# A change to a kernel

A Trainium2 kernel in Tile. Each change is traced through the code before it is run; then its result is given, and at the end why.

## The inputs

From the reference program:

~~~python
D_MODEL = 2048
BATCH = 1
SEQ = 256
DEPTH = 1
N_META = 16
N_HEADS = 8
N_KV_HEADS = 2
HEAD_DIM = 128
ATTN_WIDTH = N_HEADS * HEAD_DIM
KV_WIDTH = N_KV_HEADS * HEAD_DIM
N_IDX_HEADS = 16
IDX_DIM = 64
TOPK_MAX = 256
CONV_WIDTH = D_MODEL // 2
CONV_K = 3
D_FF = 5632
ROPE_THETA = 500000.0
ROT_DIV = 4
Q_BLOCK = 128
EPS = 1e-6
kernel_name = "hybrid_dsa_shortconv_macaron_block"
SPLITS = [ATTN_WIDTH, KV_WIDTH, KV_WIDTH, N_IDX_HEADS * IDX_DIM, IDX_DIM, N_IDX_HEADS,
          CONV_WIDTH, CONV_WIDTH, CONV_WIDTH, D_MODEL, D_MODEL]
IN_COLS = int(sum(SPLITS))
SPLIT_POINTS = [int(v) for v in np.cumsum(SPLITS)[:-1]]
_drawn_inputs = setup_inputs
def setup_inputs(seed: int = 0) -> dict:
    key = jax.random.key(seed)
    ks = jax.random.split(key, 20)
    f32 = jnp.float32
    def w(k, shape, fan_in):
        return jax.random.normal(k, shape, f32) * (fan_in ** -0.5)
    def gain(k, shape):
        return 1.0 + 0.02 * jax.random.normal(k, shape, f32)
    L = DEPTH
    return {
        "x": jax.random.normal(ks[0], (BATCH, SEQ, D_MODEL), f32),
        "meta_tokens": jax.random.normal(ks[1], (N_META, D_MODEL), f32),
        "ffn1_norm_g": gain(ks[2], (L, D_MODEL)),
        "ffn1_w_gate": w(ks[3], (L, D_MODEL, D_FF), D_MODEL),
        "ffn1_w_up": w(ks[4], (L, D_MODEL, D_FF), D_MODEL),
        "ffn1_w_down": w(ks[5], (L, D_FF, D_MODEL), D_FF),
        "mix_norm_g": gain(ks[6], (L, D_MODEL)),
        "w_in": w(ks[7], (L, D_MODEL, IN_COLS), D_MODEL),
        "q_norm_g": gain(ks[8], (L, HEAD_DIM)),
        "k_norm_g": gain(ks[9], (L, HEAD_DIM)),
        "conv_w": w(ks[10], (L, CONV_K, CONV_WIDTH), CONV_K),
        "conv_b": 0.01 * jax.random.normal(ks[11], (L, CONV_WIDTH), f32),
        "w_attn_branch": w(ks[12], (L, ATTN_WIDTH, D_MODEL), ATTN_WIDTH),
        "w_conv_branch": w(ks[13], (L, CONV_WIDTH, D_MODEL), CONV_WIDTH),
        "w_out": w(ks[14], (L, D_MODEL, D_MODEL), D_MODEL),
        "ffn2_norm_g": gain(ks[15], (L, D_MODEL)),
        "ffn2_w_gate": w(ks[16], (L, D_MODEL, D_FF), D_MODEL),
        "ffn2_w_up": w(ks[17], (L, D_MODEL, D_FF), D_MODEL),
        "ffn2_w_down": w(ks[18], (L, D_FF, D_MODEL), D_FF),
    }
def setup_inputs(seed=0):
    import zlib
    import numpy as np
    out = dict(_drawn_inputs(seed))
    spreads = {}
    factors = {'ffn1_norm_g': 4.243,
     'q_norm_g': 84.061,
     'k_norm_g': 27.85,
     'conv_b': 48.138,
     'ffn2_norm_g': 7.819}
    for name, (base, spread) in spreads.items():
        noise = np.random.default_rng([zlib.crc32(name.encode()), seed]).standard_normal(out[name].shape)
        drawn = base * np.exp(spread * noise) if base else spread * noise
        out[name] = __import__('jax').numpy.asarray(drawn.astype(out[name].dtype))
    for name, factor in factors.items():
        out[name] = (out[name] * factor).astype(out[name].dtype)
    return out
~~~

## The kernel

This version passes the check below. Parts that the changes do not touch are left out, as marked.

~~~python
from contextlib import ExitStack
import numpy as np
import concourse.bass as bass
import concourse.tile as tile
from concourse import mybir
from concourse._compat import with_exitstack
F32 = mybir.dt.float32
F32R = mybir.dt.float32r
AF = mybir.ActivationFunctionType
ALU = mybir.AluOpType
AX = mybir.AxisListType
P = 128
D = 2048
KD = D // P
FF = 5632
NF = FF // P
FHALF = NF // 2
GROUPS = 6, 5
SEQ = 256
META = 16
T = META + SEQ
H = 8
G = 2
HD = 128
HI = 16
DI = 64
CW = 1024
KC = CW // P
TOPK = 64
EPS = 1e-6
THETA = 500000.0
NEG = -3.0e38
GONE = -3.4e38
GONE_CUT = -3.2e38
SCALE = HD ** -0.5
TT = [(0, META), (META, P), (META + P, P)]
KT = [(0, P), (P, P), (2 * P, META)]
TAIL = P - META
SEEN = [META, META + P, T]
SIDE = [None, slice(0, META + P), slice(META + P, META + P + T)]
BOTH = META + P + T
NKW = DI + HI
SMALL = 3 * KD + 3 * KC + KC + 2 * HD
ROPE = 2 * 16 + 2 * 8
MM_BUFS = 4
RAW_BUFS = 3
SPLIT_BUFS = 4
AHEAD = 3
MORE = 0
MORE_RAW = 1
WARM = 4, 4, 1
LINE = 64
PITCH = 5 * LINE
LATER = LINE - META
SUB = 1024
HALF = 512
# ... lines 57 to 62 stand in the diff
JOBS_EVERY = 5
JOBS = 46
MID_JOBS = 10
MID_FROM = 3
MID_EVERY = 5
LATE_FROM = 4
LATE_EVERY = 6
DOWN_MIXED = {6: (6, 8, 9, 10), 5: (5, 6, 7)}
RAW = 2048
LAG = dict(
    spread=(0, 0, 1, 1), gather=(0, 0, 0), silu=(1, 1), times=(1,), turn=(1, 1), move=4, hi=(28, 33),
    lo=(28, 33), last_times=(1,), last_turn=(5, 5, 8, 10), last_split=12, half=(3, 3), drain=(2, 4, 3),
    act_combos=(4, 12, 19, 32), factors=(7, 10, 12), out=(1, 1, 5, 17), act_split=(9, 14, 25, 33),
# ... lines 76 to 89 stand in the diff
class Stream:
    def __init__(self, nc, raw_pool, split_pool):
        self.nc, self.raw_pool, self.split_pool = nc, raw_pool, split_pool
        self.loads, self.subs = [], []
        self.raw, self.ready = {}, {}
        self.n_loaded = self.n_split = self.at = 0
        self.blocks, self.waiting, self.steps = [], [], []
        self.first = []
        self.kept, self.done = 0, set()
        self.more, self.turn, self.ahead = [], 0, AHEAD
        self.more_raw, self.n_raw = [], 0
    def add(self, src, n, width, cuts=()):
        per = min(SUB // width, SUB // P)
        g = len(self.loads)
        self.loads.append((src, n * width, cuts))
        at = [0, *cuts, n] if cuts else [*range(0, n, per), n]
        for a, b in zip(at, at[1:]):
            view = lambda a=a, b=b: self.raw[g][:, a * width : b * width]
            self.subs.append((view, b - a, width, (g,) if b == n else ()))
    def add_part(self, name, src, made=None):
        def load(x):
            self.loads.append((x, x.shape[1], ()))
            return len(self.loads) - 1
        if name in "0A":
            self.own = load(src if name == "0" else src[:, HALF:]), name == "A" and load(made)
        g = self.own[name in "CD"]
        a, b = {"0": (0, 2), "1": (2, 4), "A": (0, 2), "B": (2, 3), "C": (0, 2), "D": (2, 4)}[name]
        self.subs.append((lambda: self.raw[g][:, a * HALF : b * HALF], b - a, HALF, (g,) if name in "1BD" else ()))
    def load_one(self, between=(), queues=()):
        src, n, cuts = self.loads[self.n_loaded]
        self.n_raw = (self.n_raw + 1) % (RAW_BUFS + len(self.more_raw))
        raw = self.more_raw[0] if self.more_raw and not self.n_raw else self.raw_pool.tile([P, RAW], F32, name="raw")
        at = [0, *(c * P for c in cuts), n]
        for a, b in zip(at, at[1:]):
            (queues.pop(0) if queues else self.nc.sync).dma_start(raw[:, a:b], src[:, a:b])
            if between:
                between.pop(0)()
        self.raw[self.n_loaded] = raw
        self.n_loaded += 1
    def load(self, upto, between=(), queues=()):
        between, queues = list(between), list(queues)
        while self.n_loaded < upto:
            self.load_one(between, queues)
    def fill(self):
        while self.n_loaded < min(len(self.loads), self.kept + RAW_BUFS + len(self.more_raw)):
            self.load_one()
    def split(self, upto):
        nc = self.nc
        while self.n_split < min(upto, len(self.subs)):
            view, kk, width, done = self.subs[self.n_split]
            self.fill()
            raw = view()
            n = kk * width
            hi, lo = self.place()
            nc.scalar.activation(hi[:, :n], raw, AF.Copy)
            nc.vector.tensor_sub(lo[:, :n], raw, hi[:, :n].bitcast(F32))
            self.ready[self.n_split] = [
                (hi[:, i * width : (i + 1) * width], lo[:, i * width : (i + 1) * width]) for i in range(kk)
            ]
            self.n_split += 1
            self.done.update(done)
            while self.kept in self.done:
                self.kept += 1
            self.fill()
    def place(self):
        if self.more:
            self.turn = (self.turn + 1) % (SPLIT_BUFS + len(self.more))
            if self.turn < len(self.more):
                return self.more[self.turn]
        return [self.split_pool.tile([P, SUB], F32R, name=n) for n in ("whi", "wlo")]
    def put(self, fn, slot):
        (self.waiting if slot % 2 else self.first).append((self.at + slot // 2, fn))
    def later(self, fn, lag=1, least=0):
        self.waiting.append((max(self.at + lag - 1, least), fn))
    def early(self, fn, lag=1, least=0):
        self.first.append((max(self.at + lag - 1, least), fn))
    def run(self, queue, upto):
        due = sorted((w for w in queue if w[0] <= upto), key=lambda w: w[0])
        queue[:] = [w for w in queue if w[0] > upto]
        for _, fn in due:
            fn()
    def next(self):
        if not self.blocks:
            self.run(self.first, self.at)
            if self.steps:
                self.steps.pop(0)()
            self.split(self.at + 1 + self.ahead)
            self.run(self.waiting, self.at)
            self.blocks = self.ready.pop(self.at)
            self.at += 1
        return self.blocks.pop(0)
    def rest(self):
        out, self.blocks = self.blocks, []
        return out
    def flush(self):
        while self.first or self.waiting:
            at = min(w[0] for w in self.first + self.waiting)
            self.run(self.first, at)
            self.run(self.waiting, at)
@with_exitstack
def tile_decoder_layer(
    ctx: ExitStack,
    tc: tile.TileContext,
    h_in: bass.AP,
    small_in: bass.AP,
    rope_in: bass.AP,
    cbias_in: bass.AP,
    ident_in: bass.AP,
    wgu1: bass.AP,
    wd1: bass.AP,
    wk: bass.AP,
    wkw: bass.AP,
    wv: bass.AP,
    wqi: bass.AP,
    wq: bass.AP,
    wcv: bass.AP,
    wgc: bass.AP,
    wga: bass.AP,
    wo: bass.AP,
    wgu2: bass.AP,
    wd2: bass.AP,
    out: bass.AP,
):
    nc = tc.nc
    const = ctx.enter_context(tc.tile_pool(name="const", bufs=1))
    raw_pool = ctx.enter_context(tc.tile_pool(name="rawp", bufs=RAW_BUFS))
    split_pool = ctx.enter_context(tc.tile_pool(name="splitp", bufs=SPLIT_BUFS))
    tmp = ctx.enter_context(tc.tile_pool(name="tmp", bufs=2))
    psum = ctx.enter_context(tc.tile_pool(name="psum", bufs=MM_BUFS, space=bass.MemoryType.PSUM))
    ctx.enter_context(tc.manual_schedule())
    st = Stream(nc, raw_pool, split_pool)
    def chunks(src, i0, i1, width=P):
        for i in range(i0, i1):
            st.add(src[i], RAW // width, width)
    st.add(wgu1[0], RAW // P, P, (4, 8, 12))
    st.add(wgu1[1], RAW // P, P, (4, 8))
    for c in range(2):
        chunks(wgu1, max(2, c * 2 * FHALF), (c + 1) * 2 * FHALF)
        chunks(wd1, c * FHALF, (c + 1) * FHALF)
    chunks(wk, 0, G)
    st.add(wkw, KD, NKW)
    chunks(wv, 0, G)
    chunks(wqi, 0, 8, 512)
    chunks(wq, 0, 8, 512)
    chunks(wcv, 0, 3 * KC)
    chunks(wgc, 0, KD * 3 // 2, 512)
    chunks(wga, 0, KD * 3 // 2, 512)
    chunks(wo, 0, KD, 512)
    gu = down = 0
    made = []
# ... lines 240 to 256 stand in the diff
    first = const.tile([P, KD + KD * T], F32, name="first")
    h = first[:, KD:].rearrange("p (k t) -> p k t", t=T)
    ht = [
        first[:, KD + 4 * T * i :][:, :1024].rearrange("p (j c) -> p j c", j=2) for i in (3, 0, 1, 2)
    ]
    act = const.tile([P, KD, 2, PITCH], F32R, name="act")
    few = const.tile([P, 4, T], F32, name="few")
    ssq, R, R2 = [few[:, 0], few[:, 1]], few[:, 2], few[:, 3]
    rcol = const.tile([P, 3, 32], F32, name="rcol")
    sums = const.tile([P, 4, 2], F32, name="sums")
    small = const.tile([P, SMALL], F32, name="small")
    rope = const.tile([P, 3, ROPE], F32, name="rope")
    cbias = const.tile([P, BOTH], F32, name="cbias")
    ident = const.tile([P, P], F32, name="ident")
    ones = const.tile([P, P], F32, name="ones")
    const.tile([P, 88], F32, name="fill")
    tmp.tile([P, 48], F32, name="fill", bufs=1)
    nc.gpsimd.memset(ones, 1.0)
    def nothing():
        pass
    def load_h(k0, k1):
        a, b = KD + k0 * T if k0 else 0, KD + k1 * T
        return lambda: nc.sync.dma_start(first[:, a:b], h_in[:, a:b])
    load_h(0, 1)()
    st.load(
        3,
        [load_h(1, 2), load_h(2, 4), nothing, load_h(4, 6), nothing, load_h(6, 10), nothing, load_h(10, 16)],
        [nc.scalar, nc.scalar],
    )
    nc.scalar.activation(rcol[:, 0, :6], ones[:, :6], AF.Copy)
    def tables():
        nc.sync.dma_start(small, small_in)
        nc.sync.dma_start(ident, ident_in)
        nc.sync.dma_start(rope, rope_in)
        nc.sync.dma_start(cbias, cbias_in)
    st.later(tables, 16)
    o = 3 * KD
    gains = [first[:, :KD]] + [small[:, i * KD : (i + 1) * KD] for i in (1, 2)]
    cw = small[:, o : o + 3 * KC].rearrange("p (c k) -> p c k", k=3)
    cb = small[:, o + 3 * KC : o + 4 * KC]
    gq = small[:, o + 4 * KC : o + 4 * KC + HD]
    gk = small[:, o + 4 * KC + HD : o + 4 * KC + 2 * HD]
    def mm_tile(name="mm"):
        return psum.tile([P, 512], F32, name=name, tag="mm")
    def aux_tile(name="aux"):
        return psum.tile([P, 2, 512], F32, name=name, tag="aux", bufs=2)
    warm = mm_tile("warm")
    for n in WARM:
        nc.tensor.matmul(
            warm[:, : n * P].rearrange("p (a t) -> p a t", t=P),
            ones, ones[:, None, :].to_broadcast([P, n, P]), start=True, stop=True,
        )
    def mac(ps, whi, wlo, xhi, xlo, first, last):
        nc.tensor.matmul(ps, whi, xhi, start=first, stop=False)
        nc.tensor.matmul(ps, whi, xlo, start=False, stop=False)
        nc.tensor.matmul(ps, wlo, xhi, start=False, stop=last)
    def fmajor(ps, xhi, xlo, n):
        for k in range(n):
            whi, wlo = st.next()
            mac(ps, whi, wlo, xhi(k), xlo(k), k == 0, k == n - 1)
    def pair(ps, whi, wlo, x, first, last):
        nc.tensor.matmul(ps.rearrange("p (a t) -> p a t", a=2), whi, x, start=first, stop=False)
        nc.tensor.matmul(ps[:, :SEQ], wlo, x[:, 0, :], start=False, stop=last)
    def paired(ps, x, n):
        for k in range(n):
            whi, wlo = st.next()
            pair(ps, whi, wlo, x(k), k == 0, k == n - 1)
    def tokens(ps_of, x, n):
        k = 0
        while k < n:
            blocks = [st.next()] + st.rest()
            for j, ps in ps_of.items():
                for i, (whi, wlo) in enumerate(blocks):
                    xhi, xlo = x(k + i, j, 0), x(k + i, j, 1)
                    nc.tensor.matmul(ps, xhi, whi, start=k + i == 0, stop=False)
                    nc.tensor.matmul(ps, xhi, wlo, start=False, stop=False)
                    nc.tensor.matmul(ps, xlo, whi, start=False, stop=k + i == n - 1)
            k += len(blocks)
    def trio(ps, x, w, first, last):
# ... lines 336 to 350 stand in the diff
            else:
                s1, s2, s3, s4 = (lambda part, q=q, i=i: mixed[i](q, part) for q in range(4))
                p1, p2, p3, p4 = (m[1], of(k, 1)), (c[1, 0], of(k + 1, 1)), (c[1, 1], s4), (c[2, 0], of(k + 1, 2))
# ... lines 354 to 360 stand in the diff
        for unit, last in plan:
            blocks = blocks + [st.next()] + st.rest()
            for ps, xx, b in unit:
                trio(ps, xx, blocks[b], id(ps) not in flat[:at], id(ps) not in flat[at + 1 :])
                at += 1
            blocks = [] if unit else blocks
            if last:
                after_mixed()
    def act_tokens(k, j, part):
        t0, n = TT[j]
        return act[:, k, part, LATER + t0 : LATER + t0 + n]
    def joined(out, ps):
        u = tmp.tile([P, T], F32, name="u", tag="sq")[:, :SEQ]
        nc.scalar.activation(u, ps[:, SEQ:], AF.Copy)
        nc.vector.tensor_add(out, ps[:, :SEQ], u)
    def add_to(x, ps, scale, pairs):
        n = x.shape[1]
        nc.vector.scalar_tensor_tensor(x, ps[:, :n], scale, x, op0=ALU.mult, op1=ALU.add)
        if pairs:
            u = tmp.tile([P, T], F32, name="u", tag="sq")[:, :SEQ]
            nc.scalar.activation(u, ps[:, SEQ:], AF.Copy, scale=scale)
            nc.vector.tensor_add(x, x, u)
    def split_into(hi, lo, src):
        nc.scalar.activation(hi, src, AF.Copy)
        nc.vector.tensor_sub(lo, src, hi.bitcast(F32))
    def parts(at):
        return (lambda k, c0=0, c1=T: act[:, k, 0, at + c0 : at + c1]), (
            lambda k, c0=0, c1=T: act[:, k, 1, at + c0 : at + c1]
        )
    def next_act(d, gain, c0, at, by_vector=False):
        x = h[:, d, c0:]
        g = gain[:, d : d + 1]
        hi, lo = (f(d, c0) for f in parts(at))
        if by_vector:
            nc.vector.tensor_scalar(hi, x, g, None, op0=ALU.mult)
        else:
            nc.scalar.activation(hi, x, AF.Copy, scale=g)
        nc.vector.scalar_tensor_tensor(lo, x, g, hi.bitcast(F32), op0=ALU.mult, op1=ALU.subtract)
    def square(d, c0):
        x = h[:, d, c0:]
        to = ssq[d % 2][:, c0:]
        sq = to if d < 2 else tmp.tile([P, T], F32, name="sq")[:, c0:]
        nc.scalar.activation(sq, x, AF.Square)
        if d > 1:
            nc.vector.tensor_add(to, to, sq)
    def rsqrt(dst, src, shape, scale, view=lambda x: x):
        n, m = shape
        v, y, z = (view(tmp.tile([P, T], F32, name=f"rs_{i}", bufs=1)[:n, :m]) for i in "vyz")
        def root():
            nc.vector.tensor_scalar(v, src, scale, EPS, op0=ALU.mult, op1=ALU.add)
            nc.scalar.activation(z, v, AF.Sqrt)
        def inverse():
            nc.vector.reciprocal(y, z)
            nc.vector.tensor_mul(z, y, y)
            nc.vector.tensor_mul(z, z, v)
            nc.vector.tensor_scalar(z, z, -0.5, 1.5, op0=ALU.mult, op1=ALU.add)
            nc.vector.tensor_mul(dst, y, z)
        return root, inverse
    def turned(dst, src, rows, cols):
        nc.vector.transpose(dst[rows * 32 : rows * 32 + 32], src[cols * 32 : cols * 32 + 32])
    def norm(row, lag, cols=False):
        box = {}
        def two(x):
            return x.rearrange("p (a t) -> p a t", a=2)
        def total():
            nc.vector.tensor_add(ssq[0], ssq[0], ssq[1])
        def across():
            for i in range(2):
                nc.tensor.matmul(row[:, i], ones, two(ssq[0])[:, i], start=True, stop=True)
            box[0] = rsqrt(two(R), row, (P, T), 1.0 / D, two)
        def inverse():
            box[0][1]()
# ... lines 433 to 450 left out
    def job(place, src, to, at, every, touch):
        box = {}
        def load():
# ... lines 454 to 456 left out
            nc.gpsimd.dma_start(box["x"], src)
        def sums(n):
            b12, b11, b22, b21 = (box["x"][:, i * HALF : (i + 1) * HALF] for i in range(4))
            to, a, b, op = (
                (b22, b22, b12, "sub"), (b12, b12, b11, "sub"), (b11, b22, b11, "add"), (b21, b21, b11, "sub")
            )[n]
            getattr(nc.vector, f"tensor_{op}")(to, a, b)
# ... lines 464 to 466 left out
        st.later(lambda: nc.gpsimd.dma_start(to, box["x"]), 1, at + every + 4)
    def ffn_features():
        n = T
        xhi, xlo = parts(LATER)
        with tc.tile_pool(name="ffn1", bufs=2, reuse_waits="tile") as fp:
# ... lines 472 to 483 left out
            for i, (src, to) in enumerate(made[:JOBS]):
                job(
                    lambda: fp.tile([P, RAW], F32, name="made", bufs=3), src, to,
# ... lines 487 to 534 left out
    def ffn_tokens():
        with ExitStack() as pools:
# ... lines 537 to 539 left out
            order_of = [*FIRST_MIXED, *(i for i in MIXED if i not in FIRST_MIXED)]
# ... lines 541 to 543 left out
            def known(key, x):
                assert key in written, key
                return x
            mixed = {
                i: lambda q, part, i=i: known(i, kept[i][q - 1][:, part] if q else halves[:, 2 * i, part, 1])
                for i in MIXED
# ... lines 550 to 553 left out
            st.more_raw = [fp.tile([P, RAW], F32, name="raws") for _ in range(MORE_RAW)]
# ... lines 555 to 564 left out
            def put(fns, slots):
                for fn, slot in zip(fns, slots, strict=True):
                    st.put(fn, slot)
            def combos(x, i, parts, key):
# ... lines 569 to 580 left out
                for part in parts:
                    n = part.shape[1]
                    out += halves_of(part[:, :, 0], part[:, :, 1], z[:, q : q + n])
# ... lines 584 to 607 left out
            def down_sum(g, n, i):
                def of(q, part):
                    if not q:
                        return known((g, i), middle[:, 2 * i, part, 1])
                    x = homes(g, n)
                    return known((g, i), x[q - 1][:, 0, part] if len(x) == 3 else x[0][:, q - 1, part])
# ... lines 614 to 617 left out
            root, inverse = rsqrt(rcol[:, 0, :2], sums[:, 0], (P, 2), 1.0 / D)
# ... lines 619 to 622 left out
            put((add_up, root, lambda: (inverse(), nc.scalar.activation(rcol[:, 1, :2], rcol[:, 0, :2], AF.Copy, scale=0.5), written.add("rcol"))), LAG["factors"])
            ends = u[:, 0::3]
            def spread(m):
                add = nc.vector.tensor_add
                return (
                    lambda: nc.scalar.activation(u[:, 1], m[1], AF.Copy),
                    lambda: add(u[:, 0], m[6], u[:, 1]),
                    lambda: add(u[:, 2], m[7], u[:, 0]),
                    lambda: add(ends, m[5][:, None, :].to_broadcast([P, 2, 512]), u[:, 0::2]),
                )
# ... lines 633 to 642 left out
            def silu():
                s = gate_of()
                return [
                    lambda j=j: nc.scalar.activation(s[:, j - 1], s[:, j - 1], AF.Silu, scale=known("rcol", rcol[:, 0, j - 1 : j]))
                    for j in (1, 2)
                ]
            def times():
                s = gate_of()
                return [lambda: nc.vector.tensor_mul(s, ends, s)]
            def turn_gated(box):
                s = gate_of()
                def one(j):
                    if j == 0:
                        box["x"] = fp.tile([P, 4, 2, P], F32, name="mt")
                    turn_block(box["x"], s, j)
                return [lambda j=j: one(j) for j in range(2)]
            def split_blocks(to, box):
                out = []
                for j in range(2):
                    x = lambda j=j: box["x"][:, :, j].rearrange("p r (f b) -> p f r b", f=4)
                    hi, lo = (to[:, :, i, j * P : (j + 1) * P].rearrange("p f (r b) -> p f r b", r=4) for i in range(2))
                    out += [
                        lambda x=x, hi=hi: nc.scalar.activation(hi, x(), AF.Copy),
                        lambda x=x, hi=hi, lo=lo: nc.vector.tensor_sub(lo, x(), hi.bitcast(F32)),
                    ]
                return out[::2], out[1::2]
            def split_last(to, m, f, g):
                split_into(to[:, :, 0], to[:, :, 1], m)
                written.update({("mid", g, f, 0), ("mid", g, f, 1)})
            turns = [0]
            def banks():
                sides = []
                for _ in range(2):
                    one, two = mm_tile("one"), mm_tile("two")
                    sides.append((aux_tile("three"), one, two))
                x, one, two = sides[turns[0] % 2]
                c = {(1, 0): x[:, 0], (2, 0): x[:, 1], (1, 1): one, (2, 1): two}
                y, six, seven = sides[1 - turns[0] % 2]
                turns[0] += 1
                return x, c, {1: y[:, 0], 5: y[:, 1], 6: six, 7: seven}
            def out_columns(d, j):
                queue = nc.gpsimd if st.n_loaded < len(st.loads) else (nc.sync, nc.scalar)[j - 1]
                queue.dma_start(out[j - 1, :, d * 512 : (d + 1) * 512], ht[d][:, j - 1])
            def half_to(to, x, j):
                scale = known("rcol", rcol[:, 1, j - 1 : j])
                nc.vector.scalar_tensor_tensor(to, x, scale, to, op0=ALU.mult, op1=ALU.add)
            def halves_to(to, x):
                for j in (1, 2):
                    half_to(to[:, j - 1], x[:, j - 1], j)
            def gather_down(d, x, c, last):
                if not last:
                    return [lambda: halves_to(ht[d], x)] + [
                        lambda j=j: half_to(ht[d + 1][:, j - 1], c[j, 1], j) for j in (1, 2)
                    ]
                def one(j, q):
                    half_to(ht[d + q][:, j - 1], c[j, q], j)
                    out_columns(d + q, j)
                return [lambda j=j, q=q: one(j, q) for j in (1, 2) for q in (0, 1)]
            def fifth(q, part):
                return known("fifth", below[:, 0, q - 1, part] if q else below[:, 1, 0, part])
            def put_last(i, slots, base):
                fns = act_combos(i)
                for fn, at in zip(fns, 5 * (slots[0],) + 8 * (slots[1],), strict=True):
                    (st.waiting if at % 2 else st.first).append((base + at // 2, fn))
            for g, n in enumerate(GROUPS):
                for f in range(n):
                    box = {}
                    x, c, m = banks()
                    if f == g == 0:
                        for i, *slots in zip(order_of, LAG["act_combos"], LAG["act_split"]):
                            if i in order_of[3:]:
                                st.put(lambda i=i, slots=slots, base=st.at: put_last(i, slots, base), LAG["factors"][-1] + 1)
                            else:
                                put(act_combos(i), 5 * (slots[0],) + 4 * (slots[1],))
                    now = {i: mixed[i] for i in (MIXED if f or g else FIRST_MIXED)}
                    if (g, f) in FIVE:
                        now[FIFTH] = fifth
                    if (g, f) == (g, 1 - g) and any(at[0] == g for at in FIVE):
# ... lines 721 to 727 stand in the diff
                    if f < n - 1:
                        put(times(), LAG["times"])
                        put(turn_gated(box), LAG["turn"])
                        st.put(lambda box=box: move_blocks(box["x"]), LAG["move"])
                        his, los = split_blocks(to, box)
                        for j in range(2):
                            st.put(his[j], LAG["hi"][j])
                            st.put(lambda lo=los[j], f=f, g=g, j=j: (lo(), written.add(("mid", g, f, j))), LAG["lo"][j])
                    else:
                        put(times(), LAG["last_times"])
                        def turn(r, box=box):
                            if r == 0:
                                box["m"] = fp.tile([P, 4, SEQ], F32, name="mt")
                            turn_columns(box["m"], gate_of(), r)
                        put([lambda r=r: turn(r) for r in range(4)], LAG["last_turn"])
                        st.put(lambda to=to, box=box, f=f, g=g: split_last(to, box["m"], f, g), LAG["last_split"])
                def middle_tokens(k, j, part, g=g):
                    return known(("mid", g, k // 4, j - 1), mid[:, k, part, (j - 1) * P : j * P])
                for q, (i, *slots) in enumerate(zip(DOWN_MIXED[n], LAG["below"], LAG["below_split"])):
                    fns = down_combos(g, q, i)
                    first = fns[0]
                    fns[0] = lambda first=first, i=i, g=g: ([known(("mid", g, i // 2, j), 0) for j in range(2)], first())
                    put(fns, 5 * (slots[0],) + (len(fns) - 5) * (slots[1],))
                for d in (0, 2):
                    x, c, m = banks()
                    every = (*DOWN_MIXED[n], *LAST_MORE)
                    now = {i: down_sum(g, every.index(i), i) for i in down_mixed(g, d)}
                    if g and d:
                        for i, *slots in zip(LAST_MORE, LAG["late_below"], LAG["late_split"]):
                            put(down_combos(g, every.index(i), i), 5 * (slots[0],) + 4 * (slots[1],))
# ... lines 758 to 764 stand in the diff
    def features(u):
        for d in ks[u]:
            next_act(d, gains[0], 0, LATER, d == 0)
    for u in range(len(ks)):
        if u <= AHEAD:
            features(u)
            st.split(u + 1)
        else:
            st.early(lambda u=u: features(u), u - AHEAD + 1)
    for d in range(KD):
        st.later(lambda d=d: square(d, 0), 5 + d * 7 // KD)
    ffn_features()
    late = {}
    with ExitStack() as mix:
        a_hi, a_lo = parts(LATER)
        mp = mix.enter_context(tc.tile_pool(name="mix", bufs=1, reuse_waits="tile"))
        small_pool = mix.enter_context(ExitStack())
        mw = small_pool.enter_context(tc.tile_pool(name="mixw", bufs=2, reuse_waits="tile"))
        zz = [mp.tile([P, 1024], F32, name=f"zz{j}", tag=f"zz{j}") for j in range(2)]
        qiT = mp.tile([P, 8, SEQ], F32, name="qiT", tag="tA")
        late_tiles = {}
# ... lines 786 to 793 stand in the diff
        nc.gpsimd.memset(vt[2], 0.0)
        keys = mp.tile([P, 3 * (META + T) + BOTH], F32, name="keys", tag="keys")
        kall = keys[:, : 3 * (META + T)].rearrange("p (g t) -> p g t", g=3)
        acc = keys[:, 3 * (META + T) :]
        zk = [mp.tile([P, G * HD + (NKW if j else HD)], F32, name=f"zk{j}") for j in range(3)]
        steps = st.steps
        def squares(ss, z, nh):
            for i in range(nh):
                junk = mw.tile([P, HD], F32, name="junk", bufs=1)[: z.shape[0]]
                nc.scalar.activation(junk, z[:, i, :], AF.Square, accum_out=ss[:, i : i + 1])
        def scaled(z, rr, nh, gain):
            for i in range(nh):
                nc.scalar.activation(z[:, i, :], z[:, i, :], AF.Copy, scale=rr[:, i : i + 1])
            nc.vector.tensor_mul(z, z, gain[:, None, :].to_broadcast([z.shape[0], nh, HD]))
        def rotation(z, j, rows, nh, half, at):
            cs = rope[:rows, j, at : at + half][:, None, :].to_broadcast([rows, nh, half])
            sn = rope[:rows, j, at + half : at + 2 * half][:, None, :].to_broadcast([rows, nh, half])
            x1, x2 = z[:, :, :half], z[:, :, half : 2 * half]
            t = mw.tile([P, 4, P], F32, name="rot", tag="rot", bufs=1)
            w = [t[:rows, i, : nh * half].rearrange("p (h d) -> p h d", d=half) for i in range(4)]
            def products():
                nc.vector.tensor_mul(w[0], x1, cs)
                nc.vector.tensor_mul(w[1], x2, sn)
                nc.vector.tensor_mul(w[2], x2, cs)
                nc.vector.tensor_mul(w[3], x1, sn)
            def sums():
                nc.vector.tensor_sub(x1, w[0], w[1])
                nc.vector.tensor_add(x2, w[2], w[3])
            return products, sums
        def rotate(*args):
            for fn in rotation(*args):
                fn()
        def take(dst, ps, j):
            n = TT[j][1]
            nc.scalar.activation(dst[:n], ps, AF.Copy, scale=rcol[:n, j, :1])
        ps = aux_tile("norm")
        norm(ps[:, 0, :T].rearrange("p (a t) -> p a t", a=2), 2, True)
        zf = {}
        def soft_tile(name):
            return mw.tile([P, 2, BOTH], F32, name=name, tag="soft")
        def visit(*fns):
            return lambda: [fn() for fn in fns]
        def keep(i, ps, rows):
            if i % 3 == 0:
                zf[i // 3] = soft_tile("zf").rearrange("p a t -> p (a t)")[:, : 3 * T].rearrange("p (i t) -> p i t", i=3)
            to = zf[i // 3][:rows, i % 3, :]
            if i < 3:
                nc.scalar.activation(to, ps[:rows, :T], AF.Copy)
            else:
                nc.vector.tensor_mul(to, ps[:, :T], R)
        for i, rows in enumerate((HD, HD, NKW, HD, HD)):
            ps = mm_tile("pkv")
            fmajor(ps[:rows, :T], a_hi, a_lo, KD)
            st.later(lambda i=i, ps=ps, rows=rows: keep(i, ps, rows))
        def kv_turn(j):
            px = aux_tile("pkv")
            for i, rows in enumerate((HD, HD, NKW, HD, HD)):
                c = (i % 3) * HD
                t0 = (TT[j], KT[j - 1])[i // 3][0]
                nc.tensor.transpose(
                    px[:, i // 3, c : c + rows], zf[i // 3][:rows, i % 3, t0 : t0 + P], ident[:rows, :rows]
                )
            st.later(
                lambda: (
                    take(zk[j], px[:, 0, : G * HD + NKW], j),
                    nc.scalar.activation(vt[j - 1], px[:, 1, : G * HD], AF.Copy),
                )
            )
        def few_turn():
            for q in range(4):
                n = 3 if q < DI // 32 else 2
                to = zk[0].rearrange("p (i c b) -> p c i b", c=4, b=32)[:, q, :n]
                turned(to, zf[0][:, :n, :32], 0, q)
                to = vt[2].rearrange("p (i c b) -> p c i b", c=4, b=32)[:, q]
                turned(to, zf[1][:, :G, T - 32 :], 0, q)
# ... lines 869 to 873 left out
        hss = mp.tile([P, 16], F32, name="hss")
        hrr = mp.tile([P, 16], F32, name="hrr")
# ... lines 876 to 896 left out
        def k_turn(j):
# ... lines 898 to 901 left out
            def after():
# ... lines 903 to 907 left out
            st.later(after)
# ... lines 909 to 917 left out
        for i in range(2):
            pi = {j: mm_tile(f"pi{j}") for j in (1, 2)}
            tokens(pi, act_tokens, KD)
# ... lines 921 to 944 left out
        def index(p, lag):
# ... lines 946 to 955 left out
            def after():
# ... lines 957 to 966 left out
            st.later(after, lag)
# ... lines 968 to 972 left out
        def mask():
# ... lines 974 to 976 left out
            for to, at, n in ((0, 0, c), (c, c + SEQ, META), (c + META, c, SEQ)):
                nc.vector.tensor_tensor(
                    acc[:, to : to + n], a[:, at : at + n], cbias[:, at : at + n], op=ALU.min
                )
        pw, pT = {}, {}
        def scores(p, lag):
# ... lines 983 to 994 left out
            def after():
# ... lines 996 to 1017 left out
            st.later(after, lag)
        def p_turn(p):
# ... lines 1020 to 1026 left out
            def after():
                tx = mp.tile([P, 2, 2, SEQ], F32, name=f"pTx{p}", tag=f"zz{p % 2}")
# ... lines 1029 to 1036 left out
            st.later(after)
        def values(p0):
            px = aux_tile("ppv")
            for i in range(2):
# ... lines 1041 to 1048 left out
                to = ys[:, 2 * p : 2 * p + 2]
                st.later(lambda to=to, ph=ph: split_into(to[:, :, 0, :], to[:, :, 1, :], ph), 1 + i)
        def place_q():
            late_tiles["qT"] = mp.tile([P, H, SEQ], F32, name="qT", tag="tB")
# ... lines 1053 to 1078 left out
        for i in range(2):
            pq = {j: mm_tile(f"pq{j}") for j in (1, 2)}
            tokens(pq, act_tokens, KD)
# ... lines 1082 to 1107 left out
        def conv_b(c, pb, y):
# ... lines 1109 to 1111 left out
            if c % 4 == 0:
                cs.append(mp.tile([P, KC // 2, 2, SEQ], F32R, name=f"cs{c // 4}", tag=f"c{c // 4}"))
            to = cs[c // 4][:, c % 4]
            split_into(to[:, 0, :], to[:, 1, :], y)
# ... lines 1116 to 1127 left out
        while steps:
# ... lines 1129 to 1131 left out
        def jobs_pool():
            small_pool.close()
            jobs.append(mix.enter_context(tc.tile_pool(name="jobs", bufs=2, reuse_waits="tile")))
        st.later(jobs_pool, 3)
        for i, (src, to) in enumerate(made[JOBS + MID_JOBS :]):
            job(
                lambda: jobs[0].tile([P, RAW], F32, name="made", bufs=2), src, to,
                st.at + LATE_FROM + i * LATE_EVERY, LATE_EVERY, i < 2,
            )
        m = [mp.tile([P, 2, 2, 512], F32, name=f"m{i}", tag=t) for i, t in enumerate(("tA", "tB"))]
        ms = {}
        def gate(pgt):
            sg = mp.tile([P, 2, 512], F32, name="sg", tag="vts")
# ... lines 1145 to 1150 left out
        places = [("c0",), ("c1",), ("zz0", "zz1"), ("tA",)]
        def attn_merge(g, pbr, sg):
# ... lines 1153 to 1155 left out
            mt = mp.tile([P, 4, SEQ], F32, name="mt", tag="keys")
# ... lines 1157 to 1160 left out
        def to_ms(g, mt):
            tags = places[g]
            n = 4 // len(tags)
            for i, tag in enumerate(tags):
                t = mp.tile([P, n, 2, SEQ], F32R, name=f"ms{4 * g + n * i}", tag=tag)
                split_into(t[:, :, 0], t[:, :, 1], mt[:, n * i : n * (i + 1)])
                ms.update({4 * g + n * i + k: t[:, k] for k in range(n)})
        def conv_out(k, j, part):
            return cs[k // 4][:, k % 4, part, (j - 1) * P : j * P]
        def attn_out(k, j, part):
            return ys[:, k, part, (j - 1) * P : j * P]
        spare = mp.tile([P, 2, 512], F32, name="spare", tag="zz0")
        def turn_h(g, r, q):
            src = h[:, 4 * g : 4 * g + 4, META:].rearrange("p f (j r b) -> p r j f b", j=2, r=4)[:, r]
            dst = (ht[g] if g else spare).rearrange("p j (f q b) -> p q j f b", f=4, q=4)[:, q]
            turned(dst, src, r, q)
        for g in range(4):
            for r in range(4):
                for q in (0, 2):
                    steps.append(lambda g=g, r=r, q=q: (turn_h(g, r, q), turn_h(g, r, q + 1)))
        steps.append(lambda: nc.scalar.activation(ht[0], spare, AF.Copy))
        for branch, merge in ((conv_out, conv_merge), (attn_out, attn_merge)):
            for g in range(4):
                box = {}
                pgt = {j: mm_tile(f"pgt{j}") for j in (1, 2)}
                tokens(pgt, act_tokens, KD)
# ... lines 1187 to 1196 left out
        late["junk"] = lambda: mp.tile([P, 512], F32, name="junk", tag="vts")
        late["x"] = lambda: mp.tile([P, 4, 2, P], F32, name="mx", tag="keys")
# ... lines 1199 to 1217 left out
        for g in range(4):
            box = {}
            po = {j: mm_tile(f"po{j}") for j in (1, 2)}
            tokens(po, lambda k, j, part: ms[k][:, part, (j - 1) * P : j * P], KD)
            st.put(lambda g=g, po=po, box=box: add_out(g, po, box), LAG["out"][0])
            st.put(lambda g=g, box=box: turn_out(g, box), LAG["out"][1])
            st.put(lambda box=box: move_blocks(box["x"]), LAG["out"][2])
            st.put(lambda g=g, box=box: to_act(g, box["x"]), LAG["out"][3])
# ... lines 1226 to 1233 left out
def _chunks(tiles):
    flat = np.ascontiguousarray(tiles.transpose(1, 0, 2)).reshape(P, -1, RAW)
# ... lines 1236 to 1243 left out
def _quads(a, b):
    k = a.shape[1] // 512
    a, b = (x.reshape(P, k // 2, 2, 512).transpose(1, 0, 2, 3) for x in (a, b))
    return np.stack([b[:, :, 0], a[:, :, 0], b[:, :, 1], a[:, :, 1]], 2).reshape(-1, P, RAW)
# ... lines 1248 to 1272 left out
def _layout(x, meta_tokens, ffn1_norm_g, ffn1_w_gate, ffn1_w_up, ffn1_w_down, mix_norm_g, w_in, q_norm_g,
# ... lines 1274 to 1296 left out
    widths = [H * HD, G * HD, G * HD, HI * DI, DI, HI, CW, CW, CW, D, D]
    at = np.concatenate([[0], np.cumsum(widths)])
# ... lines 1299 to 1309 left out
def kernel(**inputs):
# ... lines 1311 to 1315 left out
    for name in _INS:
        x = np.ascontiguousarray(laid[name])
        arrays[f"in_{name}_dram"] = x
        args.append(nc.dram_tensor(f"in_{name}_dram", x.shape, mybir.dt.from_np(x.dtype), kind="ExternalInput").ap())
    args.append(nc.dram_tensor("out_0_dram", (SEQ // P, P, D), F32, kind="ExternalOutput").ap())
# ... lines 1321 to 1324 left out
    return got.reshape(1, SEQ, D)
~~~

## The check

Each version is built for the chip and then run in the instruction-level simulator with its race detector on. The run must end, and the outputs must be finite and agree with the reference within bounds. A version can fail by a data race, a semaphore race, a deadlock, NaN or inf, wrong values, a read of memory that it has not written, or a refusal by the build. The simulator fills memory that was never written with NaN and refuses most reads of bytes that still belong to an earlier tile. Tile gives a tile its slot at its first write; tiles of one tag take their slots in the order in which the code first writes them, while other ready work may be reordered; a deadlock over slots is found when the kernel is built. The race detector takes semaphore waits and drains, with what follows from them, as order. Queue order serves between TensorE's matmuls and transposes, except in the row-tile case below; on another engine it does not order a compute instruction's write after an earlier compute instruction's read, whatever the distance. It also counts as data races, when nothing orders them, two engines on one PSUM bank and 32-partition quadrant, reads included; two matmuls from different row tiles of one tiling mode into one bank and quadrant; and two Pool instructions in which different Q7 cores both read or both write the same 16 partitions, the cores being counted from each operand's start partition. A wait on an engine's compute instruction covers its earlier compute instructions. Most reads of SBUF or PSUM bytes last written under another tensor's name are refused, padding included.

## Change 1, to the kernel above

~~~diff
--- before.py
+++ after.py
@@ -57,6 +57,7 @@
 MIXED = 1, 3, 5, 6
 FIRST_MIXED = 5,
 FIFTH = 4
+CHUNKS = 0, 1, 3, 2, 4, 5, 6, 7
 FIVE = (*((0, f) for f in range(1, GROUPS[0])), *((1, f) for f in range(GROUPS[1])))
 LAST_MORE = 3, 4
 JOBS_FROM = 24
@@ -76,14 +77,13 @@
     below=(12, 17, 22, 30, 34), below_split=(15, 20, 30, 34, 35), fifth=(5, 5, 7, 7, 9, 11, 11, 13, 13), late_below=(0, 5),
     late_split=(0, 6),
 )
-def order(n, mixed):
-    out, i = [], 0
-    while i < n:
+def order(chunks, mixed):
+    out = []
+    for i in chunks:
         if i not in mixed:
             out += [(i, "0"), (i, "1")]
         else:
             out += [(i, x) for x in "ABCD"]
-        i += 1
     return out
 def down_mixed(g, d):
     return sorted((*DOWN_MIXED[GROUPS[g]], *(LAST_MORE if g and d else ())))
@@ -240,17 +240,17 @@
     scratch = ctx.enter_context(tc.tile_pool(name="scratch", bufs=1, space=bass.MemoryType.DRAM))
     for g, n in enumerate(GROUPS):
         for f in range(n):
-            now = sorted((*MIXED, *(FIFTH,) * ((g, f) in FIVE))) if gu else FIRST_MIXED
+            now = [i for i in CHUNKS if i in MIXED or (i == FIFTH and (g, f) in FIVE)] if gu else FIRST_MIXED
             sums = {i: scratch.tile([P, RAW], F32, name=f"made{gu + i}") for i in now}
             made += [(wgu2[gu + i], x) for i, x in sums.items()]
-            for i, name in order(8, now):
+            for i, name in order(CHUNKS, now):
                 st.add_part(name, wgu2[gu + i], sums.get(i))
             gu += 8
         for d in (0, 2):
             now = down_mixed(g, d)
             sums = {i: scratch.tile([P, RAW], F32, name=f"sums{down + i}") for i in now}
             made += [(wd2[down + i], x) for i, x in sums.items()]
-            for i, name in order(2 * n, now):
+            for i, name in order(range(2 * n), now):
                 st.add_part(name, wd2[down + i], sums.get(i))
             down += 2 * n
     const.tile([P, 16], F32, name="lead")
@@ -336,15 +336,16 @@
         nc.tensor.matmul(ps, x(0), w[0], start=first, stop=False)
         nc.tensor.matmul(ps, x(0), w[1], start=False, stop=False)
         nc.tensor.matmul(ps, x(1), w[0], start=False, stop=last)
-    def quads(c, m, x, mixed, n, after_mixed, tail=False):
+    def quads(c, m, x, mixed, chunks, after_mixed, tail=False):
         def of(k, j):
             return lambda part: x(k, j, part)
         plan, joined = [], []
-        for i, name in order(n, mixed):
+        last_mixed = [i for i in chunks if i in mixed][-1]
+        for i, name in order(chunks, mixed):
             k = 2 * i
             if name in "01":
                 unit = [(c[j, q], of(k + int(name), j), 1 - q) for j in (1, 2) for q in (1, 0)]
-                if tail and i == n - 1:
+                if tail and i == chunks[-1]:
                     unit = [] if name == "0" else [
                         (c[j, q], of(k + u, j), 2 * u + 1 - q) for j in (1, 2) for q in range(2) for u in range(2)
                     ]
@@ -354,7 +355,7 @@
                 p5, p6, p7 = (m[5], s1), (m[6], s2), (m[7], s3)
                 unit = dict(A=(p1, p3), B=(p2,), C=(p5, p6), D=(p7, p4))
                 unit = [(*p, b) for b, p in enumerate(unit[name])]
-            plan.append((unit, i == max(mixed) and name == "D"))
+            plan.append((unit, i == last_mixed and name == "D"))
         flat = [id(p[0]) for unit, _ in plan for p in unit]
         at = 0
         blocks = []
@@ -721,7 +722,7 @@
                         written.discard("fifth")
                         fns = combos(halves, FIFTH, [below[:, 1, :1], below[:, 0]], "fifth")
                         put(fns, LAG["fifth"])
-                    quads(c, m, lambda k, j, part: known(("act", k // 4), act_tokens(k, j, part)), now, 8, lambda m=m: put(spread(m), LAG["spread"]))
+                    quads(c, m, lambda k, j, part: known(("act", k // 4), act_tokens(k, j, part)), now, CHUNKS, lambda m=m: put(spread(m), LAG["spread"]))
                     put(gather(x, c), LAG["gather"])
                     put(silu(), LAG["silu"])
                     to = mid[:, 4 * f : 4 * f + 4]
@@ -758,7 +759,7 @@
                     def after(m=m, d=d):
                         put(spread(m), LAG["spread"])
                         put([lambda q=q: halves_to(ht[d + q], ends if q else u[:, 1:3]) for q in range(2)], LAG["half"])
-                    quads(c, m, middle_tokens, now, 2 * n, after, g and d)
+                    quads(c, m, middle_tokens, now, range(2 * n), after, g and d)
                     put(gather_down(d, x, c, g == 1), LAG["drain"] if not g else 4 * (0,))
             st.flush()
     ks = [(k,) for k in range(6)] + [(k, k + 1) for k in range(6, KD, 2)]
@@ -786,8 +787,8 @@
         ys = mp.tile([P, H, 2, SEQ], F32R, name="ys")
         for i, (src, to) in enumerate(made[JOBS : JOBS + MID_JOBS]):
             job(
-                lambda i=i: mp.tile([P, RAW], F32, name="made", tag=("c1", "tB")[i % 2]), src, to,
-                st.at + MID_FROM + i * MID_EVERY, MID_EVERY, i < 2,
+                lambda i=i: mp.tile([P, RAW], F32, name="made", tag=("tB", "c1")[i % 2 if i < 8 else 1]), src, to,
+                st.at + MID_FROM + (i + max(i - 7, 0)) * MID_EVERY, MID_EVERY, i < 2,
             )
         vts = mp.tile([P, 4, G * HD], F32, name="vts", tag="vts")
         vt = [vts[:, j] for j in range(3)]
~~~

### Trace

1. Hunks in order.
 - The constants gain `CHUNKS = 0, 1, 3, 2, 4, 5, 6, 7`.
 - `order` walks a given sequence instead of counting to `n`.
 - The registration loop uses `CHUNKS` for `wgu2` and `range(2 * n)` for `wd2`. It touches the `made` list, the scratch tiles and `st.subs`.
 - `quads` takes `chunks`. Its tail test uses `chunks[-1]`, and the after-mixed test uses `last_mixed`. It touches PSUM tiles `c` and `m`.
 - The two callers pass `CHUNKS` and `range(2 * n)`.
 - The mid jobs swap tags `c1` and `tB`. Jobs 8 and 9 both take `c1`, at later times. They touch pool `mp`.

2. Do the stream and its consumer agree on block order? For (0,0) both use `FIRST_MIXED = 5,`: 0,1,3,2,4 as "0","1", then 5 as A to D, then 6,7. That is 7*2+4 = 18 subs. For (0,1), in `FIVE`, registration has `now` = [1,3,4,5,6], and the consumer's dict has 1,3,5,6 plus 4. Both call `order(CHUNKS, ...)`, which tests membership only. The list is 0(2), 1(4), 3(4), 2(2), 4(4), 5(4), 6(4), 7(2) = 26 subs on both sides. (1,4) is also in `FIVE` and gives the same 26. The orders agree.

3. Are the source slices right? `st.add_part(name, wgu2[gu + i], sums.get(i))` indexes by `i`, so chunk 3 still reads tensor slot gu+3. `quads` sets `k = 2 * i`, so activations follow `i` as well. `self.own` is replaced at "0" or "A" and used until the same chunk ends. Each chunk's parts stay contiguous, so no part picks up another chunk's load. Loads are appended in sub order, and `kept` advances in that order.

4. Does `made` change order? Before, `sorted` gave 1,3,4,5,6; the filter over `CHUNKS` also gives 1,3,4,5,6, since 2 is never mixed. Total: 1 + 10*5 = 51, plus down 4+4+3+5 = 16, making 67. The slices `made[:46]`, `made[46:56]` and `made[56:]` hold the same pairs. The last two mid jobs are made[54] and made[55], down sums of g=0, consumed in ffn2 long after the mix stage.

5. Does `quads` still open and close each PSUM group properly? `flat` is built from the new plan, and start and stop come from `id(ps) not in flat[:at]` and `flat[at + 1 :]`. In (0,1), the `c` tiles start in chunk 0. `m[1]`, `m[6]`, `m[5]` and `m[7]` start in chunk 1, which is first mixed in both orders. The last `m` write is in chunk 6, and `c` ends in chunk 7. Each of x[:,0], x[:,1], one, two, y[:,0], y[:,1], six and seven is its own bank, so no `first_mm` clears another group's bits, which the Trainium skill's PSUM page warns about. In (0,0) `m` is touched by chunk 5 only. Swapping 2 and 3 just permutes additions within a sum, a rounding-level difference.

6. Does `spread` fire at the right point? `last_mixed` for `CHUNKS` is 6, and 5 in (0,0); for `range(2 * n)` it equals `max(mixed)`. For n=6, d=0 it is 10, as `DOWN_MIXED` says. The tail test has `range(10)[-1]` = 9 = n-1 in old terms. The name `n` is used nowhere else in the printed body of `quads`. Closed.

7. Chunk 3 is now read earlier; are its operands written? In (0,0) it is unmixed at subs 4,5, formerly 6,7. It asks `known(("act", k // 4), ...)` with k = 6,7, so key 1. Chunk 2 has k = 4,5, also key 1, and formerly stood at sub 4. The key is therefore asked for at the same moment as before.

8. In (0,1) chunk 3 is mixed at subs 6..9, formerly 8..11, and needs `kept[3]` and `halves`. `order_of` is [5,1,3,6], so chunk 3 takes `act_combos` slot 19 and `act_split` slot 25: at+9 and at+12 from the start of (0,0). That unit lasts 18 subs, so both are issued at least 12 subs before the read. Chunk 6, the deferred one, has slots 32 and 33, thus base+16, and its read position does not move. Chunk 4's "fifth" is written by slot 13, at+6, and read at sub 12, as before.

9. Does the swap move any later slot? Subs per unit stay 18 or 26, so `put` times and `gather` times stay. A mixed chunk needs two loads for four subs and an unmixed one needs one for two, so the raw rotation meets the longer sequence two subs earlier. `fill` stays bounded by `kept + RAW_BUFS + len(self.more_raw)`, so no load overtakes a held buffer: with four places, load L+4 needs L done.

10. Mid jobs. Let S be `st.at` at the start of mix. Loads for i=0..7 fall at S+3,8,...,38 on tB,c1,...,tB,c1. For i=8 it is S+3+9*5 = S+48, and for i=9 S+3+11*5 = S+58, both on c1. The store is at load+9. On c1: 8/17, 18/27, 28/37, 38/47, 48/57, 58/67. On tB: 3/12, 13/22, 23/32, 33/42. Every load follows the previous store on its tag, so no tile is claimed while an earlier one still has reads to be issued.

11. Who else uses tB? `qT` of [P, 8, 256] fp32 is 8 KiB, the size of a job tile. Formerly tB was held until S+57 (job 9 at 48, stored 57); now it is free from S+42. A tenant that followed the old last job follows the new one too. `m1` comes later still.

12. Who else uses c1? `cs1` comes next, first written by `conv_b` at c=4. The subs: wk 4, wkw 2, wv 4, wqi 16, wq 16, so conv begins at S+42. Each c takes three chunks of two subs, so c=4 covers S+66..S+71, and its product needs all three. Its split therefore falls at about S+71 or later, after the store at S+67. The margin is a few subs. The conv loop's exact order is in lines left out, so the printed lines decide only this much. Tile's slot wait orders the actual DMA completion: the `cs1` write waits for the store, which is written before it, so no cycle shows.

13. Does `touch` still cover both tags? `i < 2` is job 0 on tB and job 1 on c1, the first tile of each tag. The late jobs start after conv in another pool. Job 9's store is done by S+67, well before they begin at about S+94.

14. Space: the tags' sizes are unchanged, 8 KiB each. No instruction kind is added, so no new operand rule arises.

15. Weighing: the riskiest new access is job 9's tile on c1, live S+58 to S+67 against `cs1`. It is closed by `if c % 4 == 0:` with c=4's weights beginning at S+66 and ending at S+71. The early read of chunk 3 is closed by `LAG["act_split"]`. No fault is found; the residual doubt is an unseen c1 tenant. The forecast is a pass.

Verdict before the run: it passes the check (chance of passing: 85 in 100).

### Result

The version passed the check. It also gave the right result on a Trainium2 chip.

## Why change 1 passed

A near version deadlocked:

~~~text
DeadlockException: Deadlock detected!
Tile made_10169 (needed by I-10170, InstDMACopy from kernel.py::458) is waiting for a slot of tag 'c1' of pool 'mix' (bufs=1); all of that tag's slots are held by made_10022.
Tile raw_10436 (needed by I-10437, InstDMACopy from kernel.py::124) is waiting for a slot of tag 'raw' (without tag= or offset=, a tile's tag is its name) of pool 'rawp' (bufs=3); all of that tag's slots are held by raw_10218, raw_10296, raw_10361.
If the tiles on a line above must be live at the same time, raise bufs= for their tag or give some of them another tag.
  line 1322, in kernel: with tile.TileContext(nc) as tc:
~~~

From that version to this one:

~~~diff
--- before.py
+++ after.py
@@ -789,5 +789,5 @@
             job(
                 lambda i=i: mp.tile([P, RAW], F32, name="made", tag=("tB", "c1")[i % 2 if i < 8 else 1]), src, to,
-                st.at + MID_FROM + (i + max(i - 8, 0)) * MID_EVERY, MID_EVERY, i < 2,
+                st.at + MID_FROM + (i + max(i - 7, 0)) * MID_EVERY, MID_EVERY, i < 2,
             )
         vts = mp.tile([P, 4, G * HD], F32, name="vts", tag="vts")
~~~

The easiest place to break is the run of jobs on `c1`. `("tB", "c1")[i % 2 if i < 8 else 1]` puts jobs 7, 8 and 9 all there, and `mix` has one slot per tag. With S the stream position at the start of mix, a job loads at S+3+5·(i + extra) and stores at its load + 9, by `at + every + 4`.

Here `max(i - 7, 0)` gives loads at 38, 48 and 58 and stores at 47, 57 and 67, so each load follows the previous store. The near version's `max(i - 8, 0)` puts job 8 at S+43, before job 7's store at S+47. The only release of job 7's tile is then written after the load that needs it, and both DMAs are on `nc.gpsimd`.

The message says that `made_10169` waits for `c1`, held by `made_10022`. These are likely jobs 8 and 7. The `raw` line is likely the stream stalled behind that wait. In the near version job 9, at S+53 against job 8's store at S+52, would have been in order, so only the one pair collides.

The chunk order holds because registration and `quads` both walk `order(CHUNKS, ...)`.

The trace in hindsight. Step 10 decided it: its `c1` list, 38/47, 48/57, 58/67, recounts correctly and is exactly what the near version breaks at 43 against 47.

Step 4 is false in "made[54] and made[55], down sums of g=0". The list has 26 entries for g=0 gate and up sums, 8 down sums (indices 26 to 33), then 25 for g=1. So 54 and 55 are the sums of chunks 1 and 3 of unit (1,4). The slices are unchanged all the same.

Step 15 ranked `cs1` after job 9 as riskiest. The one-sub gaps between `c1` jobs were tighter. Step 12 rested on left-out lines for the conv order; the pass settles that doubt for the simulator, and the chip run gave the right result.

To carry over. When a change puts consecutive jobs on one single-slot tag, compute each job's load and the previous job's store in stream positions. A load written before that store, on the same queue under `tc.manual_schedule()`, deadlocks at build.
